# Transformer layer with gated recurrence, latent attention and convolutional feed-forward

A Trainium2 kernel in Tile, and a series of changes to it. Each change is traced through the code, then its result is given.

The kernel runs one layer over 1024 prompt columns and 128 sample columns, in three column groups of 384. `phase_b` computes the recurrent heads, `phase_c` the latent attention, `phase_d` the output projection with its norm, and `ffn` the convolved, gated feed-forward and the final norm. Most large products are three TensorE matmuls on `hi` and `lo` halves made by `split`, `wload` or an inline copy and subtraction, accumulated in PSUM and read out by VectorE or ScalarE. Background work is written as Python generators in `self.bg` and `self.slow`; `step` and `drain` decide where their instructions stand in the code. The framework derives waits from tile accesses, and tiles of one tag share `bufs` slots, taken at first write and freed after the last accessor.

## The inputs

The reference program's inputs, by name, type and shape:

~~~text
x_prompt: float32 [1, 1024, 1024]
x_sample: float32 [8, 16, 1024]
c_prompt: float32 [1, 1024]
c_sample: float32 [8, 1024]
cache_kv_latent: float32 [1, 8, 1024, 256]
cache_k_rope: float32 [1, 8, 1024, 64]
state_hgrn: float32 [1, 8, 4, 128, 128]
state_ffn_conv: float32 [1, 8, 2, 2816]
w_ada: float32 [1, 1024, 6144]
b_ada: float32 [1, 6144]
norm_mix_gain: float32 [1, 1024]
w_in: float32 [1, 1024, 2752]
hg_lb_logits: float32 [2, 512]
hg_norm_gain: float32 [1, 128]
mla_q_norm_gain: float32 [1, 384]
mla_kv_norm_gain: float32 [1, 256]
w_uq: float32 [1, 384, 768]
w_uk: float32 [1, 256, 4, 128]
w_uv: float32 [1, 256, 4, 128]
w_out: float32 [1, 1024, 1024]
norm_ffn_gain: float32 [1, 1024]
w_up: float32 [1, 1024, 5632]
conv_w: float32 [1, 3, 2816]
conv_b: float32 [1, 2816]
w_down: float32 [1, 2816, 1024]
final_norm_gain: float32 [1024]
~~~

## The kernel

This version passes the check below. Parts that the changes do not touch are left out, as marked.

~~~python
import math
from contextlib import ExitStack
from itertools import chain
import numpy as np
import concourse.bacc as bacc
import concourse.bass as bass
import concourse.tile as tile
from concourse import mybir
from concourse.bass_utils import run_bass_kernel_spmd
F32 = mybir.dt.float32
F32R = mybir.dt.float32r
U8 = mybir.dt.uint8
AF = mybir.ActivationFunctionType
ALU = mybir.AluOpType
AX = mybir.AxisListType
P = 128
DM = 1024
SEQ = 1024
NB = 8
DS = 16
NSMP = NB * DS
T = SEQ + NSMP
PAST = 1024
HH = 4
QL = 384
KVL = 256
ROPE = 64
DFF = 2816
NFF = DFF // P
EPS = 1e-6
SCALE = (128 + 64) ** -0.5
HSCALE = 128 ** -0.5
KT = DM // P
TG = 384
NTG = 3
NT = T // P
EXT = 2 + SEQ + NB * (DS + 2)
CV = EXT - 2
NEG = -3.0e38
SH1, SC1, G1, SH2, SC2, G2 = range(6)
ADA_BLOCKS = (
# ... lines 42 to 46 left out
V_BADA = 0
V_GMIX = 48
V_GFFN = 56
V_GFIN = 64
V_QG = 72
V_KVG = 75
V_HGG = 77
V_LB = 78
V_CW = 86
V_CB = 152
NV = 174
LEVELS = (0, 1, 2, 4, 8, 16)
def _masks():
# ... lines 60 to 62 left out
    for i, h in enumerate(LEVELS):
        if h == 0:
            ok = s[:, None] == t[None, :]
        else:
            ok = (
                (s[:, None] // (2 * h) == t[None, :] // (2 * h))
# ... lines 69 to 73 left out
def _rope_tables():
    half = ROPE // 2
    inv = (10000.0 ** (-np.arange(half) / half)).astype(np.float32)
    pos = np.concatenate([np.arange(SEQ), np.tile(PAST + np.arange(DS), NB)]).astype(np.float32)
    ang = (pos[None, :] * inv[:, None]).astype(np.float32)
    cos = np.cos(ang.astype(np.float64)).astype(np.float32)
    sin = np.sin(ang.astype(np.float64)).astype(np.float32)
    return np.tile(cos, (4, 1)), np.concatenate([-sin, sin, -sin, sin], 0)
def layout(i):
# ... lines 83 to 96 left out
    def unit(a):
        return a.reshape(a.shape[0] // P, P, a.shape[1]).transpose(1, 0, 2)
    def cols(a, o, n=P):
        return unit(a[:, o:o + n])
# ... lines 101 to 126 left out
    def ch(a):
        return a.reshape(-1, P).T
# ... lines 129 to 134 left out
    for j in range(4):
        for b in range(9):
            sel[32 * j + b, b] = 1
    bm = (np.arange(P)[:, None] // DS == np.arange(NB)[None, :]).astype(f)
    r["cst"] = c(np.concatenate([np.eye(P, dtype=f), np.ones((P, P), f), sel, bm], 1))
    r["msk"] = _masks()
    co, si = _rope_tables()
    r["rope"] = c(np.stack([co, si]))
    return r
OUTS = {
    "y": (KT, P, T),
# ... lines 146 to 148 left out
    "ss_o": (HH, P, NB, P),
    "cv_o": (P, NFF, 9, 2),
}
def unlayout(o):
    y = o["y"].reshape(DM, T).T
    lat = o["lat_o"].reshape(KVL, T).T
    kpe = o["kpe_o"].T
    cv = o["cv_o"].transpose(2, 3, 1, 0).reshape(9, 2, DFF)
    c = np.ascontiguousarray
    return (
        c(y[:SEQ]).reshape(1, SEQ, DM),
        c(y[SEQ:]).reshape(NB, DS, DM),
        c(lat[:SEQ]).reshape(1, 1, SEQ, KVL),
        c(kpe[:SEQ]).reshape(1, 1, SEQ, ROPE),
# ... lines 163 to 169 left out
class Layer:
    def __init__(self, tc, I, O, ctx):
        self.tc, self.nc, self.I, self.O = tc, tc.nc, I, O
        e = ctx.enter_context
        self.cp = e(tc.tile_pool(name="cp", bufs=1))
        self.wp = e(tc.tile_pool(name="wp", bufs=1))
        self.up = e(tc.tile_pool(name="up", bufs=1))
        self.pp = e(tc.tile_pool(name="pp", bufs=1, space=bass.MemoryType.PSUM))
        self.dp = e(tc.tile_pool(name="dp", bufs=1, space=bass.MemoryType.DRAM))
        self.n = 0
        self.lab = "k"
        self.bg, self.slow = [], []
    def name(self, s):
        self.n += 1
        import sys
        f = sys._getframe(2).f_code.co_name
        return f"{f}_{s}{self.n}"
    def u(self, shape=(P, T), dt=F32, s="u"):
        return self.up.tile(list(shape), dt, tag="u", bufs=24, name=self.name(s))
    def b(self, shape=(P, T), dt=F32, s="b"):
        return self.up.tile(list(shape), dt, tag="b", bufs=12, name=self.name(s))
    def s(self, shape, dt=F32):
        return self.up.tile(list(shape), dt, tag="s", bufs=6, name=self.name("s"))
    def t(self, n=1, k="t"):
        return self.up.tile([P, n], F32, tag="t", bufs=12, name=self.name(k))
    def ps(self, tag="mm"):
        return self.pp.tile([P, 512], F32, tag=tag, bufs=4, name=self.name(tag))
    def const(self, shape, dt=F32):
        return self.cp.tile(list(shape), dt, name=self.name("c"))
    def step(self, n):
        for _ in range(n):
            self.advance(self.bg)
        for _ in range(2):
            self.advance(self.slow)
    def advance(self, gens):
        for g in list(gens):
            if next(g, self) is self:
                gens.remove(g)
    def drain(self, gens=None):
        while gens or (gens is None and self.bg):
            self.advance(gens or self.bg)
    def wload(self, src, shape, eng=None, new=None):
        nc = self.nc
        w = new or self.w
        raw, hi, lo = w(shape), w(shape, F32R), w(shape, F32R)
        nc.sync.dma_start(raw, src)
        nc.scalar.copy(hi, raw)
        (eng or nc.gpsimd).tensor_sub(lo, raw, hi.bitcast(F32))
        return hi, lo
    def w(self, shape, dt=F32):
        return self.wp.tile(list(shape), dt, tag="w", bufs=7, name=self.name("w"))
    def split(self, hi, lo, raw):
        self.nc.scalar.copy(hi, raw)
        self.nc.vector.tensor_sub(lo, raw, hi.bitcast(F32))
    def mm3(self, out, w, x, start, stop):
        mm = self.nc.tensor.matmul
        mm(out, lhsT=w[0], rhs=x[0], start=start, stop=False)
        mm(out, lhsT=w[0], rhs=x[1], start=False, stop=False)
        mm(out, lhsT=w[1], rhs=x[0], start=False, stop=stop)
    def rstd(self, r, v, l):
        nc = self.nc
        nc.scalar.activation(l, v, AF.Ln)
        nc.scalar.activation(r, l, AF.Exp, scale=-0.5)
        nc.vector.tensor_mul(l, r, r)
        nc.vector.scalar_tensor_tensor(l, v, -0.5, l, op0=ALU.mult, op1=ALU.mult)
        nc.vector.scalar_tensor_tensor(r, l, 1.5, r, op0=ALU.add, op1=ALU.mult)
    def ms(self, v, sq, n, tag="bg"):
        nc = self.nc
        w = sq.shape[-1]
        for o in range(0, w, 512):
            m = min(512, w - o)
            p = self.ps(tag)
            nc.tensor.matmul(p[:, :m], lhsT=self.ones, rhs=sq[:, o:o + m], start=True, stop=True)
            nc.vector.tensor_scalar(v[:, o:o + m], p[:, :m], 1.0 / n, EPS, op0=ALU.mult, op1=ALU.add)
    def explog(self):
        self.tc.keep_in_program_order(self.nc.scalar.preload_act_table_set("natural_log_exp_and_others"))
    def constants(self):
# ... lines 247 to 254 left out
        ct = self.s([P, KT, 32])
        nc.sync.dma_start(ct, I["c"])
        nc.sync.dma_start(self.vec, I["vecs"])
        nc.sync.dma_start(cst, I["cst"])
        mf = self.s([P, len(LEVELS), 32])
        nc.sync.dma_start(mf, I["msk"])
        nc.vector.tensor_copy(self.msk, mf)
        sg = self.s([P, KT, 32])
        nc.scalar.activation(sg, ct, AF.Sigmoid)
        self.explog()
        nc.vector.tensor_mul(self.sc, ct, sg)
        V = self.vec
# ... lines 267 to 280 left out
        nc.vector.tensor_scalar(self.omlb, self.lb, -1.0, 1.0, op0=ALU.mult, op1=ALU.add)
    def ada_load(self, b, new=None):
        w = [(new or self.u)([P, 4, 256], s="wa") for _ in range(2)]
        for i in range(2):
            self.nc.sync.dma_start(w[i], self.I["w_ada"][b, :, 4 * i:4 * i + 4])
        return w
# ... lines 287 to 311 left out
    def ada_rest(self):
        for b in range(8, 24):
            w = self.ada_load(b, self.b)
            yield
            yield from self.ada(b, w)
    def smod(self, m, i):
        return self.mod[:, m, i, 1:9].unsqueeze(2).to_broadcast([P, NB, DS])
    def modulate(self, t, kt, sc, sh, lo, hi):
        nc = self.nc
        n = min(hi, SEQ)
        if n > lo:
            nc.scalar.activation(t[:, lo:n], t[:, lo:n], AF.Identity, bias=self.mod[:, sh, kt, 0:1], scale=self.mod[:, sc, kt, 0:1])
        if hi > SEQ:
            v = t[:, SEQ:T].rearrange("p (b t) -> p b t", t=DS)
            nc.vector.tensor_mul(v, v, self.smod(sc, kt))
            nc.vector.tensor_add(v, v, self.smod(sh, kt))
    def front(self):
# ... lines 329 to 333 left out
        def load(g):
            for kt in range(KT):
                nc.sync.dma_start(xs[kt][:, cs[g]], I["x"][kt, :, cs[g]])
        def stats(g):
            for kt in range(KT):
                self.sumsq(acc[:, cs[g]], xs[kt][:, cs[g]], kt == 0, nc.vector)
            self.ms(v[:, cs[g]], acc[:, cs[g]], DM, "mm")
            self.rstd(r[:, cs[g]], v[:, cs[g]], acc[:, cs[g]])
# ... lines 342 to 350 left out
        def prep(kt, g):
            x = xs[kt]
            nc.gpsimd.tensor_mul(x[:, cs[g]], x[:, cs[g]], r[:, cs[g]])
            self.modulate(x, kt, SC1, SH1, TG * g, TG * g + TG)
            self.split(h[kt][0][:, cs[g]], h[kt][1][:, cs[g]], x[:, cs[g]])
        def mult(kt, g):
            for i in range(2):
                self.mm3(banks[3 * i + g][:, :TG], (ws[i][0][:, kt], ws[i][1][:, kt]), (h[kt][0][:, cs[g]], h[kt][1][:, cs[g]]), kt == 0, kt == KT - 1)
# ... lines 359 to 383 left out
        return outs
    def unit(self, j, scale=None, steps=3, new=None):
        nc = self.nc
        w = self.wload(self.I["w_in"][j], [P, KT, P])
# ... lines 388 to 416 left out
    def hgrn(self, hd, hf, hg, hq, v):
# ... lines 418 to 433 left out
        A = self.s([P, NT, 32])
        AF_ = self.b([P, NT, P], s="AF")
        nc.gpsimd.memset(AF_, 0.0)
        for li, h in enumerate(LEVELS + (32,)):
# ... lines 438 to 440 left out
            else:
                X = self.b(s="X")
                def vw(a, i):
                    return a[:, :ns].rearrange("p (n two h) -> p n two h", two=2, h=h)[:, :, i]
# ... lines 445 to 482 left out
        X = self.b([P, 8, 2, 64], s="X")
        def half(a, i):
            return a[:, :SEQ].rearrange("p (j c t) -> p j c t", c=2, t=64)[:, :, i]
# ... lines 486 to 511 left out
        S = self.b([P, 8, P], s="S")
# ... lines 513 to 536 left out
        for o in range(0, NT, 4):
            m = min(4, NT - o)
            pb = self.ps("bg")
            for j in range(o, o + m):
                c = slice(P * (j - o), P * (j - o) + P)
                nc.tensor.matmul(pb[:, c], lhsT=v[:, j], rhs=AF_[:, j], start=True, stop=j == 0)
                if 0 < j < 8:
                    nc.tensor.matmul(pb[:, c], lhsT=S[:, j - 1], rhs=hq[:, P * j:P * j + P], start=False, stop=True)
                elif j == 8:
                    for b in range(NB):
                        nc.tensor.matmul(
# ... lines 548 to 553 left out
        vv, r = self.b(s="vv"), self.b(s="r")
        self.ms(vv, sq, P)
        yield
        self.rstd(r, vv, sq)
        nc.gpsimd.tensor_mul(gate, gate, ot)
        nc.vector.tensor_mul(ot, gate, r)
        nc.scalar.dma_start(self.mix[hd], ot)
        yield
    def phase_b(self):
        self.mix = [self.dp.tile([P, T], F32, name=self.name("mix")) for _ in range(8)]
        first = self.front()
        vs = [None] * HH
        for hd in range(HH):
            if hd == 0:
                hf, hg = first
            else:
                hf, hg = self.unit(3 * hd), self.unit(3 * hd + 1)
            hq = self.unit(3 * hd + 2, HSCALE)
            if hd % 2 == 0:
                vs[hd], vs[hd + 1] = self.vpair(hd // 2)
            self.drain()
            self.bg.append(self.hgrn(hd, hf, hg, hq, vs[hd]))
            if hd == 0:
                self.slow.append(self.ada_rest())
    def normed(self, tiles, g, n):
        nc, V = self.nc, self.vec
        acc, sq = self.b(s="acc"), self.b(s="sq")
        nc.scalar.activation(acc, tiles[0], AF.Square)
        for t in tiles[1:]:
            nc.scalar.activation(sq, t, AF.Square)
            nc.vector.tensor_add(acc, acc, sq)
        yield
        v, r = self.b(s="v"), sq
        self.ms(v, acc, n)
        yield
        self.rstd(r, v, acc)
        yield
        for i, t in enumerate(tiles):
            nc.vector.scalar_tensor_tensor(t, t, V[:, g + i:g + i + 1], r, op0=ALU.mult, op1=ALU.mult)
    def rope(self, t, new):
        nc = self.nc
        q = new(s="rq")
        for i in range(4):
            d, e = 32 * i, 32 * (i ^ 1)
            nc.sync.dma_start(q[d:d + 32], t[e:e + 32])
        yield
        yield
        nc.gpsimd.tensor_mul(t, t, self.cos)
        nc.vector.tensor_mul(q, q, self.sin)
        nc.vector.tensor_add(t, t, q)
        yield
        yield
    def latent_q(self, cq):
        yield from self.normed(cq, V_QG, QL)
        for t in cq:
            hi, lo = self.u(dt=F32R, s="cqh"), self.u(dt=F32R, s="cql")
            self.split(hi, lo, t)
            self.cqs.append((hi, lo))
            yield
    def latent_kv(self, lat):
        nc = self.nc
        yield from self.normed(lat, V_KVG, KVL)
        for j, t in enumerate(lat):
            nc.scalar.dma_start(self.O["lat_o"][j], t)
            hi, lo = self.b([P, SEQ], F32R, s="lh"), self.b([P, SEQ], F32R, s="ll")
            self.split(hi, lo, t[:, :SEQ])
            nc.gpsimd.tensor_copy(self.lat_s[:, j], t[:, SEQ:])
            self.lats.append((hi, lo))
            yield
    def rope_k(self, kp):
        nc = self.nc
        yield from self.rope(kp, self.b)
        nc.scalar.dma_start(self.O["kpe_o"], kp[:ROPE])
        self.kph, self.kpl = self.b([P, SEQ], F32R, s="kh"), self.b([P, SEQ], F32R, s="kl")
        self.split(self.kph, self.kpl, kp[:, :SEQ])
        nc.gpsimd.tensor_copy(self.kp_s, kp[:, SEQ:])
        yield
    def rope_q(self, h, rr):
        nc = self.nc
        yield from self.rope(rr, self.u)
        a, b = self.u([P, SEQ], F32R, s="qs"), self.u([P, SEQ], F32R, s="qs")
        nc.scalar.copy(a[:64], rr[:64, :SEQ])
        nc.vector.tensor_sub(a[64:], rr[:64, :SEQ], a[:64].bitcast(F32))
        nc.scalar.copy(b[64:], rr[64:, :SEQ])
        nc.vector.tensor_sub(b[:64], rr[64:, :SEQ], b[64:].bitcast(F32))
        self.qs[h], self.qs[h + 1] = a, b
        for j in range(2):
            src = rr[64 * j:64 * j + 64, SEQ:].rearrange("p (b t) -> p b t", t=DS)
            for d in range(2):
                nc.vector.tensor_copy(self.qp_s[64 * d:64 * d + 64, :, h + j], src)
        yield
    def mla_in(self):
        nc, I, V = self.nc, self.I, self.vec
        cq = [self.unit(12 + j, steps=4) for j in range(3)]
        kp = self.unit(17, steps=4)
        self.drain()
        self.smp = self.b([P, 7, P], s="smp")
        self.lat_s, self.kp_s, self.qn_s = self.smp[:, :2], self.smp[:, 2], self.smp[:, 3:]
        self.cqs, self.lats = [], []
        self.cos, self.sin = self.b(s="cos"), self.b(s="sin")
        nc.sync.dma_start(self.cos, I["rope"][0])
        nc.sync.dma_start(self.sin, I["rope"][1])
        self.bg.append(self.latent_q(cq))
        lat = [self.unit(15, steps=2, new=self.b)]
        self.drain()
        self.bg.append(self.rope_k(kp))
        lat.append(self.unit(16, steps=2, new=self.b))
        self.drain()
        self.bg.append(self.latent_kv(lat))
        self.q, self.qs = [None] * HH, [None] * HH
        self.qp_s = self.b([P, NB, HH, DS], s="qps")
        order = (4, 0, 1, 5, 2, 3)
        wq = {}
        for n, u in enumerate(order):
            if n % 2 == 0:
                pr = order[n:n + 2]
                raw, hi, lo = self.w([P, 2, 3, P]), self.w([P, 2, 3, P], F32R), self.w([P, 2, 3, P], F32R)
                for i, j in enumerate(pr):
                    nc.sync.dma_start(raw[:, i], I["w_uq"][:, j])
                self.split(hi, lo, raw)
                for i, j in enumerate(pr):
                    wq[j] = (hi[:, i], lo[:, i])
            if n == 3:
                self.wuk, self.wuv = [], []
                for a, m in ((self.wuk, "w_uk"), (self.wuv, "w_uv")):
                    raw, hi, lo = self.w([P, 2, 512]), self.u([P, 2, 512], F32R), self.u([P, 2, 512], F32R)
                    nc.sync.dma_start(raw, self.I[m])
                    self.split(hi, lo, raw)
                    a += [hi, lo]
            w = wq[u]
            if u < 4:
                hi, lo = self.u([P, SEQ], F32R, s="qh"), self.u([P, SEQ], F32R, s="ql")
                self.q[u] = (hi, lo)
            else:
                raw = self.u(s="qr")
            for g in range(NTG):
                c = slice(TG * g, TG * g + TG)
                p = self.ps()
                for k in range(3):
                    self.mm3(p[:, :TG], (w[0][:, k], w[1][:, k]), (self.cqs[k][0][:, c], self.cqs[k][1][:, c]), k == 0, k == 2)
                if u >= 4:
                    nc.scalar.copy(raw[:, c], p[:, :TG])
                else:
                    m = min(TG, SEQ - TG * g)
                    c = slice(TG * g, TG * g + m)
                    nc.scalar.copy(hi[:, c], p[:, :m])
                    nc.vector.tensor_sub(lo[:, c], p[:, :m], hi[:, c].bitcast(F32))
                    if m < TG:
                        nc.scalar.copy(self.qn_s[:, u], p[:, m:TG])
                self.step(1)
            if u >= 4:
                self.bg.append(self.rope_q(2 * (u - 4), raw))
        self.drain()
    def keys(self, pr):
        nc = self.nc
        K = []
        for h in (2 * pr, 2 * pr + 1):
            hi, lo = self.u([P, SEQ], F32R, s="Kh"), self.u([P, SEQ], F32R, s="Kl")
            for o in (0, 512):
                p = self.ps()
                for c in range(2):
                    w = [a[:, c, P * h:P * h + P] for a in self.wuk]
                    self.mm3(p, w, [a[:, o:o + 512] for a in self.lats[c]], c == 0, c == 1)
                nc.scalar.copy(hi[:, o:o + 512], p)
                nc.vector.tensor_sub(lo[:, o:o + 512], p, hi[:, o:o + 512].bitcast(F32))
            K.append((hi, lo))
        V = []
        for q in range(2):
            hi, lo = self.u([P, 4, 256], F32R, s="Vh"), self.u([P, 4, 256], F32R, s="Vl")
            for j in range(4):
                p = self.ps()
                o = 512 * q + P * j
                for c in range(2):
                    w = [a[:, c, 256 * pr:256 * pr + 256] for a in self.wuv]
                    self.mm3(p[:, :256], [a[:, o:o + P] for a in self.lats[c]], w, c == 0, c == 1)
                nc.scalar.copy(hi[:, j], p[:, :256])
                nc.vector.tensor_sub(lo[:, j], p[:, :256], hi[:, j].bitcast(F32))
            V.append((hi, lo))
        return K, V
    def softmax(self, pieces):
        nc = self.nc
        mx = []
        for p, _ in pieces:
            m = self.t()
            nc.vector.tensor_reduce(m, p, axis=AX.X, op=ALU.max)
            mx.append(m)
        m = mx[0]
        for o in mx[1:]:
# ... lines 742 to 780 left out
    def values(self, h, pj, Ps, V):
        nc = self.nc
        po = self.ps("bg")
        nk = 2 * pj + 2
        Ts = []
        for k in range(0, nk, 2):
            pb = self.ps("bg")
            last = k == nk - 2
            w = 384 if last else 512
            nc.tensor.transpose(pb[:, 0:128], Ps[0][:, P * k:P * k + P], self.ident)
            nc.tensor.transpose(pb[:, 128:256], Ps[1][:, P * k:P * k + P], self.ident)
            if not last:
                nc.tensor.transpose(pb[:, 256:384], Ps[0][:, P * k + P:P * k + 256], self.ident)
            nc.tensor.transpose(pb[:, w - 128:w], Ps[1][:, P * k + P:P * k + 256], self.ident)
            t = self.b([P, 2, 512], F32R, s="T")
            nc.scalar.copy(t[:, 0, :w], pb[:, :w])
            nc.vector.tensor_sub(t[:, 1, :w], pb[:, :w], t[:, 0, :w].bitcast(F32))
            Ts.append(t)
        for k in range(nk):
            vv = [a[:, k % 4, P * (h % 2):P * (h % 2) + P] for a in V[k // 4]]
            t = Ts[k // 2]
            if k == nk - 1:
                self.mm3(po[:, 128:256], vv, (t[:, 0, 256:384], t[:, 1, 256:384]), False, True)
            else:
                c = slice(256 * (k % 2), 256 * (k % 2) + 256)
                self.mm3(po[:, :256], vv, (t[:, 0, c], t[:, 1, c]), k == 0, False)
        o = self.s([P, 256])
        nc.scalar.copy(o, po[:, :256])
        nc.scalar.dma_start(self.mix[4 + h][:, 256 * pj:256 * pj + 256], o)
    def sample_mla(self):
# ... lines 811 to 826 left out
        for pr in range(NB // 2):
            bs = (2 * pr, 2 * pr + 1)
            lT, ln_ = [], []
            kp = self.u([P, PAST], s="kp")
            nc.sync.dma_start(kp, I["kpeT"][pr])
            for b in bs:
                a = [self.u([P, PAST], s="lT") for _ in range(2)]
                for c in range(2):
                    nc.sync.dma_start(a[c], I["latT"][b, :, c])
                lT.append(a)
            for b in bs:
                a = [self.u([P, 4, KVL], s="ln") for _ in range(2)]
                for c in range(2):
                    nc.sync.dma_start(a[c], I["lat"][b, :, 4 * c:4 * c + 4])
                ln_.append(a)
            pt = self.b([P, T], s="Ps")
            nc.gpsimd.memset(pt[:, PAST:], 0.0)
            def score(d, o, w):
                for j, b in enumerate(bs):
                    r = slice(64 * j, 64 * j + 64)
                    if o < PAST:
                        sl = slice(o, o + w)
                        k = [lT[j][c][:, sl] for c in range(2)] + [kp[r, sl]]
                    else:
                        sl = slice(DS * b, DS * b + DS)
                        k = [self.lat_s[:, c, sl] for c in range(2)] + [self.kp_s[r, sl]]
                    for c in range(2):
                        mm(d[r, :w], lhsT=ql[:, c, b], rhs=k[c], start=c == 0, stop=False, tile_position=(0, 64 * j))
                    mm(d[r, :w], lhsT=self.qp_s[r, b], rhs=k[2], start=False, stop=True, tile_position=(64 * j, 64 * j))
            new = self.s([P, DS])
            pb = self.ps("bg")
            score(pb, PAST, DS)
            nc.scalar.copy(new, pb[:, :DS])
            ps = []
            for o in (0, 512):
                ps.append(self.ps("bg"))
                score(ps[-1], o, 512)
                yield
            mx = [self.t() for _ in range(3)]
            for o, a in enumerate((ps[0], ps[1], new)):
                nc.vector.tensor_reduce(mx[o], a, axis=AX.X, op=ALU.max)
            nc.vector.tensor_max(mx[0], mx[0], mx[1])
# ... lines 869 to 872 left out
                nc.scalar.activation(pt[:, 512 * o:512 * o + 512], ps[o], AF.Exp, bias=mx[0], accum_out=ls[o])
            for j, b in enumerate(bs):
                r = slice(64 * j, 64 * j + 64)
                nc.scalar.activation(pt[r, PAST + DS * b:PAST + DS * b + DS], new[r], AF.Exp, bias=mx[0][r], accum_out=ls[2][r])
            nc.vector.tensor_add(ls[0], ls[0], ls[1])
            nc.vector.tensor_add(ls[0], ls[0], ls[2])
            nc.vector.reciprocal(ls[0], ls[0])
            nc.vector.tensor_scalar_mul(pt, pt, ls[0])
            yield
            yield
            yield
            PT = self.u([P, NT, P], s="PT")
            for o in range(0, NT, 4):
                m = min(4, NT - o)
                pb = self.ps("bg")
                for j in range(m):
                    nc.tensor.transpose(pb[:, P * j:P * j + P], pt[:, P * (o + j):P * (o + j) + P], self.ident)
                nc.scalar.copy(PT[:, o:o + m], pb[:, :P * m].rearrange("p (j t) -> p j t", t=P))
            yield
            po = self.ps("bg")
            for k in range(NT):
                for j in range(2):
                    rhs = ln if k == 8 else ln_[j][k // 4][:, k % 4]
                    mm(po[64 * j:64 * j + 64, :KVL], lhsT=PT[:, k, 64 * j:64 * j + 64], rhs=rhs, start=k == 0, stop=k == NT - 1, tile_position=(0, 64 * j))
            ol = self.s([P, KVL])
# ... lines 898 to 906 left out
        wv = self.u([P, 2, 512], s="wv")
        nc.sync.dma_start(wv, I["w_uv"])
        pb = self.ps("bg")
        for h in range(HH):
            for c in range(2):
                mm(pb[:, P * h:P * h + P], lhsT=wv[:, c, P * h:P * h + P], rhs=ql[:, c, :, h], start=c == 0, stop=c == 1)
        os_ = self.u([P, HH, P], s="os")
        nc.scalar.copy(os_, pb.rearrange("p (h t) -> p h t", t=P))
        for h in range(HH):
            nc.scalar.dma_start(self.mix[4 + h][:, SEQ:], os_[:, h])
        yield
    def phase_c(self):
        nc = self.nc
        self.mla_in()
        pend = None
        for pr in range(2):
            K, V = self.keys(pr)
            if pr == 1:
                self.bg.append(self.sample_mla())
            for i in range(2):
                h = 2 * pr + i
                for pj in range(4):
                    Ps = self.scores(h, pj, K[i])
                    if pend:
                        self.values(*pend)
                    pend = (h, pj, Ps, V)
                    self.step(2)
        self.values(*pend)
    def mixed(self, g):
        nc = self.nc
        ms = []
        for k in range(0, KT, 3):
            n = min(3, KT - k)
            raw, hi, lo = self.u([P, 3, TG], s="mr"), self.u([P, 3, TG], F32R, s="mh"), self.u([P, 3, TG], F32R, s="ml")
            for i in range(n):
                nc.sync.dma_start(raw[:, i], self.mix[k + i][:, TG * g:TG * g + TG])
            self.split(hi[:, :n], lo[:, :n], raw[:, :n])
            ms += [(hi[:, i], lo[:, i]) for i in range(n)]
        return ms
    def proj_out(self, g, ms):
        nc = self.nc
        c = slice(TG * g, TG * g + TG)
        acc = self.s([P, TG])
        for d in range(KT):
            w = self.wload(self.I["w_out"][d], [P, KT, P], nc.vector)
            p = self.ps()
            for k in range(KT):
                self.mm3(p[:, :TG], (w[0][:, k], w[1][:, k]), ms[k], k == 0, k == KT - 1)
            self.residual(self.x2[d], p, d, g, G1)
            self.sumsq(acc, self.x2[d][:, c], d == 0, nc.vector)
            self.step(2)
        return acc
    def sumsq(self, acc, x, first, eng=None):
        nc = self.nc
        eng = eng or nc.gpsimd
        if first:
            nc.scalar.activation(acc, x, AF.Square)
        else:
            sq = self.s([P, TG])
            nc.scalar.activation(sq, x, AF.Square)
            eng.tensor_add(acc, acc, sq)
    def norm2(self, g, acc):
        nc = self.nc
        c = slice(TG * g, TG * g + TG)
        r, v = self.s([P, TG]), self.s([P, TG])
        self.ms(v, acc, DM)
        yield
        self.rstd(r, v, acc)
        yield
        for d in range(KT):
            if d % 2 == 1:
                yield
            t = self.u([P, T], s="t")
            nc.gpsimd.tensor_mul(t[:, c], self.x2[d][:, c], r)
            self.modulate(t, d, SC2, SH2, TG * g, TG * g + TG)
            self.split(self.h2[d][0][:, c], self.h2[d][1][:, c], t[:, c])
    def phase_d(self):
        nc, I = self.nc, self.I
        self.x2 = [self.b(s="x2") for _ in range(KT)]
        for d in range(KT):
            nc.sync.dma_start(self.x2[d], I["x"][d])
        accs = [self.proj_out(g, self.mixed(g)) for g in range(2)]
        self.drain()
        ms = self.mixed(2)
        self.h2 = [(self.u(dt=F32R, s="h2h"), self.u(dt=F32R, s="h2l")) for _ in range(KT)]
        self.bg.append(chain(self.norm2(0, accs[0]), self.norm2(1, accs[1])))
        self.w0 = self.wload(I["w_up"][0, 0], [P, KT, P], nc.vector, self.b)
        acc = self.proj_out(2, ms)
        self.drain()
        self.bg.append(self.norm2(2, acc))
    def residual(self, x2, p, d, g, m):
        nc = self.nc
        lo = TG * g
        hi = min(lo + TG, SEQ)
        nc.vector.scalar_tensor_tensor(x2[:, lo:hi], p[:, :hi - lo], self.mod[:, m, d, 0:1], x2[:, lo:hi], op0=ALU.mult, op1=ALU.add)
        if hi - lo < TG:
            t = self.s([P, P])
            nc.vector.tensor_mul(t.rearrange("p (b t) -> p b t", t=DS), p[:, hi - lo:TG].rearrange("p (b t) -> p b t", t=DS), self.smod(m, d))
            nc.vector.tensor_add(x2[:, SEQ:], x2[:, SEQ:], t)
    def ffn(self):
        nc, I, V = self.nc, self.I, self.vec
        sin, sout = self.s([P, NFF, NB, 2]), self.s([P, NFF, 9, 2])
        nc.sync.dma_start(sin, I["st_c"])
        groups = [(q, 2) for q in range(0, NFF - 4, 2)] + [(NFF - 4, 4)]
        for q, GR in groups:
            gs = []
            ext, cv, wa, wv, gt, pv = {}, {}, {}, {}, {}, {}
            def up_a(j, gg):
                if j not in ext:
                    ext[j] = self.b([P, EXT], s="ext")
                    wa[j] = self.wload(I["w_up"][j, 0], [P, KT, P]) if j else self.w0
                    nc.gpsimd.memset(ext[j][:, :2], 0.0)
                    nc.gpsimd.tensor_copy(self.seqs(ext[j], 2)[:, :, :2], sin[:, j])
                for g in gg:
                    p = self.ps()
                    self.gemm(p, wa[j], g)
                    self.step(2)
                    lo, hi = TG * g, min(TG * g + TG, SEQ)
                    nc.scalar.copy(ext[j][:, 2 + lo:2 + hi], p[:, :hi - lo])
                    if hi - lo < TG:
                        nc.scalar.copy(self.seqs(ext[j], 2)[:, :, 2:], p[:, hi - lo:TG].rearrange("p (b t) -> p b t", t=DS))
            def conv(j):
                e = ext[j]
                nc.gpsimd.tensor_copy(sout[:, j, :8], e[:, SEQ:SEQ + 18 * 8].rearrange("p (n c) -> p n c", c=18)[:, :, :2])
                nc.gpsimd.tensor_copy(sout[:, j, 8], e[:, EXT - 2:])
                c = cv[j] = self.b([P, EXT], s="cv")
                w = [V[:, V_CW + NFF * i + j:V_CW + NFF * i + j + 1] for i in range(3)]
                nc.vector.tensor_scalar(c[:, :CV], e[:, :CV], w[0], V[:, V_CB + j:V_CB + j + 1], op0=ALU.mult, op1=ALU.add)
                for i in (1, 2):
                    nc.vector.scalar_tensor_tensor(c[:, :CV], e[:, i:i + CV], w[i], c[:, :CV], op0=ALU.mult, op1=ALU.add)
                nc.scalar.activation(c[:, :CV], c[:, :CV], AF.Gelu)
            def up_v(j, gg):
                if j not in wv:
                    wv[j] = self.wload(I["w_up"][j, 1], [P, KT, P])
                for g in gg:
                    pv[j, g] = self.ps()
                    self.gemm(pv[j, g], wv[j], g)
            def gate(j):
                t = self.b(s="g")
                c = cv[j]
                for g in range(NTG):
                    p = pv[j, g]
                    lo, hi = TG * g, min(TG * g + TG, SEQ)
                    nc.vector.tensor_mul(t[:, lo:hi], c[:, lo:hi], p[:, :hi - lo])
                    if hi - lo < TG:
                        nc.vector.tensor_mul(
                            t[:, SEQ:].rearrange("p (b t) -> p b t", t=DS),
                            self.seqs(c, 2)[:, :, :DS], p[:, hi - lo:TG].rearrange("p (b t) -> p b t", t=DS))
                gh, gl = self.u(dt=F32R, s="gh"), self.u(dt=F32R, s="gl")
                self.split(gh, gl, t)
                gs.append((gh, gl))
            js = range(q, q + GR)
            if q == 0:
                for j in js:
                    up_a(j, (0, 1))
                up_v(0, (0, 1))
                self.drain()
                for j in js:
                    up_a(j, (2,))
                    conv(j)
                up_v(0, (2,))
                gate(0)
                up_v(1, (0, 1, 2))
                gate(1)
            else:
                for j in js:
                    up_a(j, (0, 1, 2))
                    conv(j)
                    up_v(j, (0, 1, 2))
                    gate(j)
            end = q + GR == NFF
            ws = [self.wload(I["w_down"][j], [P, DM], nc.vector if end else None, self.u if j > q + 1 else None) for j in js]
            order = [(d, g) for g in (2, 0, 1) for d in range(KT)] if end else [(d, g) for d in range(KT) for g in range(NTG)]
            for d, g in order:
                c = slice(TG * g, TG * g + TG)
                p = self.ps("bg")
                for i in range(GR):
                    self.mm3(p[:, :TG], [a[:, P * d:P * d + P] for a in ws[i]], [a[:, c] for a in gs[i]], i == 0, i == GR - 1)
                self.residual(self.x2[d], p, d, g, G2)
                if end:
                    if d == 0:
                        acc = self.s([P, TG])
                    self.sumsq(acc, self.x2[d][:, c], d == 0, nc.vector)
                    if d == KT - 1:
                        if g == 2:
                            self.explog()
                        self.bg.append(self.final(g, acc))
                        if g == 1:
                            self.bg.reverse()
                    elif d in ((3, 5) if g == 1 else (3, 4, 5)):
                        self.step(1)
        self.drain()
        nc.scalar.dma_start(self.O["cv_o"], sout)
    def seqs(self, a, o):
        return a[:, SEQ + o:SEQ + o + NB * (DS + 2)].rearrange("p (b t) -> p b t", t=DS + 2)
    def gemm(self, p, w, g):
        c = slice(TG * g, TG * g + TG)
        for k in range(KT):
            self.mm3(p[:, :TG], (w[0][:, k], w[1][:, k]), [a[:, c] for a in self.h2[k]], k == 0, k == KT - 1)
    def final(self, g, acc):
        nc = self.nc
        c = slice(TG * g, TG * g + TG)
        v, r = self.s([P, TG]), self.s([P, TG])
        self.ms(v, acc, DM, "mm")
        yield
        self.rstd(r, v, acc)
        yield
        for d in range(KT):
            y = self.u([P, TG], s="y")
            gain = self.vec[:, V_GFIN + d:V_GFIN + d + 1]
            if g == 2 or d % 3 == 2:
                nc.gpsimd.tensor_mul(y, self.x2[d][:, c], r)
                nc.scalar.mul(y, y, gain)
            else:
                nc.vector.scalar_tensor_tensor(y, self.x2[d][:, c], gain, r, op0=ALU.mult, op1=ALU.mult)
            (nc.scalar if g == 1 else nc.sync).dma_start(self.O["y"][d, :, c], y)
        yield
def body(tc, I, O):
    with ExitStack() as ctx:
        L = Layer(tc, I, O, ctx)
        L.constants()
        L.phase_b()
        L.phase_c()
        L.phase_d()
        L.ffn()
def kernel(**inputs):
    arrays = layout(inputs)
    nc = bacc.Bacc("TRN2", target_bir_lowering=False, num_devices=1)
    I = {k: nc.dram_tensor(f"in_{k}", a.shape, mybir.dt.from_np(a.dtype), kind="ExternalInput").ap() for k, a in arrays.items()}
    O = {k: nc.dram_tensor(f"out_{k}", list(s), F32, kind="ExternalOutput").ap() for k, s in OUTS.items()}
    with tile.TileContext(nc) as tc:
        body(tc, I, O)
    r = run_bass_kernel_spmd(nc, [{f"in_{k}": a for k, a in arrays.items()}], core_ids=[0])
    return unlayout({k: r.results[0][f"out_{k}"] for k in OUTS})
~~~

## The check

Each version is built for the chip and then run in the instruction-level simulator with its race detector on. The run must end, and the outputs must be finite and agree with the reference within bounds. A version can fail by a data race (a PSUM bank conflict among them), a semaphore race, a deadlock, NaN or inf, wrong values, a read of memory that it has not written, or a refusal by the build. The simulator fills memory that was never written with NaN and refuses most reads of bytes that still belong to an earlier tile. Tile gives a tile its slot at its first write; tiles of one tag take their slots in the order in which the code first writes them, while other ready work may be reordered; a deadlock over slots is found when the kernel is built.

## Change 1, to the kernel above

~~~diff
--- before.py
+++ after.py
@@ -208,10 +208,9 @@
     def drain(self, gens=None):
         while gens or (gens is None and self.bg):
             self.advance(gens or self.bg)
-    def wload(self, src, shape, eng=None, new=None):
-        nc = self.nc
-        w = new or self.w
-        raw, hi, lo = w(shape), w(shape, F32R), w(shape, F32R)
+    def wload(self, src, shape, eng=None):
+        nc = self.nc
+        raw, hi, lo = self.w(shape), self.w(shape, F32R), self.w(shape, F32R)
         nc.sync.dma_start(raw, src)
         nc.scalar.copy(hi, raw)
         (eng or nc.gpsimd).tensor_sub(lo, raw, hi.bitcast(F32))
@@ -597,11 +596,9 @@
             d, e = 32 * i, 32 * (i ^ 1)
             nc.sync.dma_start(q[d:d + 32], t[e:e + 32])
         yield
-        yield
         nc.gpsimd.tensor_mul(t, t, self.cos)
         nc.vector.tensor_mul(q, q, self.sin)
         nc.vector.tensor_add(t, t, q)
-        yield
         yield
     def latent_q(self, cq):
         yield from self.normed(cq, V_QG, QL)
@@ -879,8 +876,6 @@
             nc.vector.reciprocal(ls[0], ls[0])
             nc.vector.tensor_scalar_mul(pt, pt, ls[0])
             yield
-            yield
-            yield
             PT = self.u([P, NT, P], s="PT")
             for o in range(0, NT, 4):
                 m = min(4, NT - o)
@@ -977,7 +972,7 @@
             if d % 2 == 1:
                 yield
             t = self.u([P, T], s="t")
-            nc.gpsimd.tensor_mul(t[:, c], self.x2[d][:, c], r)
+            nc.vector.tensor_mul(t[:, c], self.x2[d][:, c], r)
             self.modulate(t, d, SC2, SH2, TG * g, TG * g + TG)
             self.split(self.h2[d][0][:, c], self.h2[d][1][:, c], t[:, c])
     def phase_d(self):
@@ -990,7 +985,6 @@
         ms = self.mixed(2)
         self.h2 = [(self.u(dt=F32R, s="h2h"), self.u(dt=F32R, s="h2l")) for _ in range(KT)]
         self.bg.append(chain(self.norm2(0, accs[0]), self.norm2(1, accs[1])))
-        self.w0 = self.wload(I["w_up"][0, 0], [P, KT, P], nc.vector, self.b)
         acc = self.proj_out(2, ms)
         self.drain()
         self.bg.append(self.norm2(2, acc))
@@ -1007,14 +1001,14 @@
         nc, I, V = self.nc, self.I, self.vec
         sin, sout = self.s([P, NFF, NB, 2]), self.s([P, NFF, 9, 2])
         nc.sync.dma_start(sin, I["st_c"])
-        groups = [(q, 2) for q in range(0, NFF - 4, 2)] + [(NFF - 4, 4)]
-        for q, GR in groups:
+        GR = 2
+        for q in range(0, NFF, GR):
             gs = []
             ext, cv, wa, wv, gt, pv = {}, {}, {}, {}, {}, {}
             def up_a(j, gg):
                 if j not in ext:
                     ext[j] = self.b([P, EXT], s="ext")
-                    wa[j] = self.wload(I["w_up"][j, 0], [P, KT, P]) if j else self.w0
+                    wa[j] = self.wload(I["w_up"][j, 0], [P, KT, P])
                     nc.gpsimd.memset(ext[j][:, :2], 0.0)
                     nc.gpsimd.tensor_copy(self.seqs(ext[j], 2)[:, :, :2], sin[:, j])
                 for g in gg:
@@ -1074,8 +1068,8 @@
                     conv(j)
                     up_v(j, (0, 1, 2))
                     gate(j)
+            ws = [self.wload(I["w_down"][j], [P, DM]) for j in js]
             end = q + GR == NFF
-            ws = [self.wload(I["w_down"][j], [P, DM], nc.vector if end else None, self.u if j > q + 1 else None) for j in js]
             order = [(d, g) for g in (2, 0, 1) for d in range(KT)] if end else [(d, g) for d in range(KT) for g in range(NTG)]
             for d, g in order:
                 c = slice(TG * g, TG * g + TG)
@@ -1086,7 +1080,7 @@
                 if end:
                     if d == 0:
                         acc = self.s([P, TG])
-                    self.sumsq(acc, self.x2[d][:, c], d == 0, nc.vector)
+                    self.sumsq(acc, self.x2[d][:, c], d == 0, nc.vector if g == 1 else nc.gpsimd)
                     if d == KT - 1:
                         if g == 2:
                             self.explog()
@@ -1114,12 +1108,12 @@
         for d in range(KT):
             y = self.u([P, TG], s="y")
             gain = self.vec[:, V_GFIN + d:V_GFIN + d + 1]
-            if g == 2 or d % 3 == 2:
+            if d % 3 == 2:
                 nc.gpsimd.tensor_mul(y, self.x2[d][:, c], r)
                 nc.scalar.mul(y, y, gain)
             else:
                 nc.vector.scalar_tensor_tensor(y, self.x2[d][:, c], gain, r, op0=ALU.mult, op1=ALU.mult)
-            (nc.scalar if g == 1 else nc.sync).dma_start(self.O["y"][d, :, c], y)
+            nc.sync.dma_start(self.O["y"][d, :, c], y)
         yield
 def body(tc, I, O):
     with ExitStack() as ctx:
~~~

The change simplifies `wload`, drops the `w0` preload and several yields, uses pairs throughout `ffn`, and moves some work between engines and queues. Two things are to be checked: whether the first pass's tiles for `wa[0]`, `wa[1]` and `wv[0]` can all get `w` slots, and whether the last pass's `acc`, `v`, `r` and `sq` can always get `s` slots beside `sout`.

In the first pass `up_a(0, (0, 1))`, `up_a(1, (0, 1))` and `up_v(0, (0, 1))` each call `wload`, which takes `raw`, `hi` and `lo` from seven `w` slots. A `raw` is last read by its own `tensor_sub`. When `wv[0]` is loaded, `wa[0]` and `wa[1]` hold two slots each, and its three make seven. The next `wload` is in `up_v(1, (0, 1, 2))`, behind the group-2 `gemm` of all three weights. `norm2(2)` takes no `w` tile.

In the last pass the groups run 2, 0, 1. During group 0, `sout`, two accumulators and the `v` of `final(2)` hold four of six `s` slots. At `d` = 4 `sq` is a fifth; its `tensor_add` precedes the step that writes `r`, a sixth at most. `rstd` is the last user of the old accumulator and `v`. Group 1 has the same count for `final(0)`, whose `r` comes at `d` = 5. In the drain `final(1)` writes `v` beside `sout`, its `acc` and one `r`. Every first write finds a slot.

Verdict: it passes the check.

Result: the version passed the check.

## Change 2, on top of change 1

~~~diff
--- before.py
+++ after.py
@@ -189,7 +189,7 @@
     def b(self, shape=(P, T), dt=F32, s="b"):
         return self.up.tile(list(shape), dt, tag="b", bufs=12, name=self.name(s))
     def s(self, shape, dt=F32):
-        return self.up.tile(list(shape), dt, tag="s", bufs=6, name=self.name("s"))
+        return self.up.tile(list(shape), dt, tag="s", bufs=5, name=self.name("s"))
     def t(self, n=1, k="t"):
         return self.up.tile([P, n], F32, tag="t", bufs=12, name=self.name(k))
     def ps(self, tag="mm"):
@@ -984,7 +984,8 @@
         self.drain()
         ms = self.mixed(2)
         self.h2 = [(self.u(dt=F32R, s="h2h"), self.u(dt=F32R, s="h2l")) for _ in range(KT)]
-        self.bg.append(chain(self.norm2(0, accs[0]), self.norm2(1, accs[1])))
+        for g in range(2):
+            self.bg.append(self.norm2(g, accs[g]))
         acc = self.proj_out(2, ms)
         self.drain()
         self.bg.append(self.norm2(2, acc))
@@ -1070,7 +1071,7 @@
                     gate(j)
             ws = [self.wload(I["w_down"][j], [P, DM]) for j in js]
             end = q + GR == NFF
-            order = [(d, g) for g in (2, 0, 1) for d in range(KT)] if end else [(d, g) for d in range(KT) for g in range(NTG)]
+            order = [(d, g) for g in range(NTG) for d in range(KT)] if end else [(d, g) for d in range(KT) for g in range(NTG)]
             for d, g in order:
                 c = slice(TG * g, TG * g + TG)
                 p = self.ps("bg")
@@ -1080,14 +1081,10 @@
                 if end:
                     if d == 0:
                         acc = self.s([P, TG])
-                    self.sumsq(acc, self.x2[d][:, c], d == 0, nc.vector if g == 1 else nc.gpsimd)
+                    self.sumsq(acc, self.x2[d][:, c], d == 0, nc.vector if g == NTG - 1 else nc.gpsimd)
                     if d == KT - 1:
-                        if g == 2:
-                            self.explog()
                         self.bg.append(self.final(g, acc))
-                        if g == 1:
-                            self.bg.reverse()
-                    elif d in ((3, 5) if g == 1 else (3, 4, 5)):
+                    elif d > 2:
                         self.step(1)
         self.drain()
         nc.scalar.dma_start(self.O["cv_o"], sout)
~~~

The change cuts tag `s` to five slots, queues `norm2(0)` and `norm2(1)` as separate generators, and runs the last `ffn` pass in group order without `explog`. Two things are to be checked: whether every `r` and `v` of `norm2` gets an `s` slot while `accs` and `proj_out`'s `acc` are live, and whether `final`'s tiles get theirs beside `sout` and the next `acc`.

`accs[0]` and `accs[1]` wait for `norm2`, and `proj_out(2, ms)` writes a third `acc` at `d` = 0: three `s` slots. `self.step(2)` then advances `self.bg` twice. The first advance runs `self.ms(v, acc, DM)` in both generators, so two `v` tiles make five of five. The second enters `rstd` of group 0: `nc.scalar.activation(l, v, AF.Ln)` reuses the accumulator, and `nc.scalar.activation(r, l, AF.Exp, scale=-0.5)` first writes `r`, a sixth tile.

`accs[0]` and group 0's `v` are used again by the vector lines of `rstd` that follow `r`. `accs[1]` and its `v` wait for group 1's `r`, which is behind group 0's in first-write order. The third `acc` is completed only through the `t` of `residual` and the `sq` of `sumsq` from `d` = 1, later `s` tiles too. All five holders wait for the tile that waits for them.

In the last `ffn` pass `sout`, two accumulators, `v` and one of `sq`, `t` or `r` make five, so `final` fits. The circle in `phase_d` deadlocks the build.

Verdict: it deadlocks.

Result: the version deadlocked.

~~~text
DeadlockException: Deadlock detected!
Tile norm2_s1189_7658 (needed by I-7669, InstActivation from kernel.py::231) is waiting for a slot of tag 's' of pool 'up' (bufs=5); all of that tag's slots are held by norm2_s1190_7659, norm2_s1193_7664, proj_out_s1032_6833, proj_out_s1118_7303, proj_out_s1183_7621.
Tile proj_out_mm1238_7916 (needed by I-7917, InstMatmult from kernel.py::225) is waiting for a slot of tag 'mm' of pool 'pp' (bufs=4); all of that tag's slots are held by proj_out_mm1198_7684, proj_out_mm1210_7752, proj_out_mm1224_7830, proj_out_mm1232_7878.
[cut]
~~~

## Change 3, on top of change 1

~~~diff
--- before.py
+++ after.py
@@ -1,6 +1,5 @@
 import math
 from contextlib import ExitStack
-from itertools import chain
 import numpy as np
 import concourse.bacc as bacc
 import concourse.bass as bass
@@ -189,7 +188,7 @@
     def b(self, shape=(P, T), dt=F32, s="b"):
         return self.up.tile(list(shape), dt, tag="b", bufs=12, name=self.name(s))
     def s(self, shape, dt=F32):
-        return self.up.tile(list(shape), dt, tag="s", bufs=6, name=self.name("s"))
+        return self.up.tile(list(shape), dt, tag="s", bufs=5, name=self.name("s"))
     def t(self, n=1, k="t"):
         return self.up.tile([P, n], F32, tag="t", bufs=12, name=self.name(k))
     def ps(self, tag="mm"):
@@ -984,7 +983,8 @@
         self.drain()
         ms = self.mixed(2)
         self.h2 = [(self.u(dt=F32R, s="h2h"), self.u(dt=F32R, s="h2l")) for _ in range(KT)]
-        self.bg.append(chain(self.norm2(0, accs[0]), self.norm2(1, accs[1])))
+        for g in range(2):
+            self.bg.append(self.norm2(g, accs[g]))
         acc = self.proj_out(2, ms)
         self.drain()
         self.bg.append(self.norm2(2, acc))
@@ -1070,7 +1070,7 @@
                     gate(j)
             ws = [self.wload(I["w_down"][j], [P, DM]) for j in js]
             end = q + GR == NFF
-            order = [(d, g) for g in (2, 0, 1) for d in range(KT)] if end else [(d, g) for d in range(KT) for g in range(NTG)]
+            order = [(d, g) for g in range(NTG) for d in range(KT)] if end else [(d, g) for d in range(KT) for g in range(NTG)]
             for d, g in order:
                 c = slice(TG * g, TG * g + TG)
                 p = self.ps("bg")
@@ -1080,14 +1080,10 @@
                 if end:
                     if d == 0:
                         acc = self.s([P, TG])
-                    self.sumsq(acc, self.x2[d][:, c], d == 0, nc.vector if g == 1 else nc.gpsimd)
+                    self.sumsq(acc, self.x2[d][:, c], d == 0, nc.vector if g == NTG - 1 else nc.gpsimd)
                     if d == KT - 1:
-                        if g == 2:
-                            self.explog()
                         self.bg.append(self.final(g, acc))
-                        if g == 1:
-                            self.bg.reverse()
-                    elif d in ((3, 5) if g == 1 else (3, 4, 5)):
+                    elif d > 2:
                         self.step(1)
         self.drain()
         nc.scalar.dma_start(self.O["cv_o"], sout)
~~~

The change drops the `chain` import, gives tag `s` five slots, advances two `norm2` generators side by side, and reorders the last `ffn` pass. Two things are to be checked: whether the last pass's `acc`, `sq`, `v` and `r` fit the `s` slots beside `sout`, and whether both `norm2` generators can first write `r` while their `v` and all three accumulators are held.

In the last pass `sout` is held until its store. While group 1 is projected, the `acc` of group 0, the current `acc` and the `v` of `final(0)` bring the count to four. At `d` = 4 `sq` is a fifth, last read by its `tensor_add`; the step after it writes `r`, again a fifth. `rstd` then ends the old `acc` and `v`. In group 2 the `t` of `residual` is released before `sq` is written. This pass fits five slots.

In `phase_d` three accumulators are live once `proj_out(2, ms)` has done `d` = 0. The following `self.step(2)` advances both generators twice. After the first advance each has written its `v` in `self.ms(v, acc, DM)`: five of five held. In the second, group 0's `rstd` must first write `r`.

Its accumulator and `v` are needed by the `rstd` lines after `r`. Group 1's accumulator and `v` need an `r` that comes later in first-write order. The third accumulator needs the `t` and `sq` of `d` = 1, later still. No holder can be released before `r` gets a slot: a deadlock.

Verdict: it deadlocks.

Result: the version deadlocked.

~~~text
DeadlockException: Deadlock detected!
Tile norm2_s1189_7658 (needed by I-7669, InstActivation from kernel.py::230) is waiting for a slot of tag 's' of pool 'up' (bufs=5); all of that tag's slots are held by norm2_s1190_7659, norm2_s1193_7664, proj_out_s1032_6833, proj_out_s1118_7303, proj_out_s1183_7621.
Tile proj_out_mm1238_7916 (needed by I-7917, InstMatmult from kernel.py::224) is waiting for a slot of tag 'mm' of pool 'pp' (bufs=4); all of that tag's slots are held by proj_out_mm1198_7684, proj_out_mm1210_7752, proj_out_mm1224_7830, proj_out_mm1232_7878.
[cut]
~~~

## Change 4, on top of change 1

~~~diff
--- before.py
+++ after.py
@@ -1070,7 +1070,7 @@
                     gate(j)
             ws = [self.wload(I["w_down"][j], [P, DM]) for j in js]
             end = q + GR == NFF
-            order = [(d, g) for g in (2, 0, 1) for d in range(KT)] if end else [(d, g) for d in range(KT) for g in range(NTG)]
+            order = [(d, g) for g in range(NTG) for d in range(KT)] if end else [(d, g) for d in range(KT) for g in range(NTG)]
             for d, g in order:
                 c = slice(TG * g, TG * g + TG)
                 p = self.ps("bg")
@@ -1080,14 +1080,10 @@
                 if end:
                     if d == 0:
                         acc = self.s([P, TG])
-                    self.sumsq(acc, self.x2[d][:, c], d == 0, nc.vector if g == 1 else nc.gpsimd)
+                    self.sumsq(acc, self.x2[d][:, c], d == 0, nc.vector if g == NTG - 1 else nc.gpsimd)
                     if d == KT - 1:
-                        if g == 2:
-                            self.explog()
                         self.bg.append(self.final(g, acc))
-                        if g == 1:
-                            self.bg.reverse()
-                    elif d in ((3, 5) if g == 1 else (3, 4, 5)):
+                    elif d > 2:
                         self.step(1)
         self.drain()
         nc.scalar.dma_start(self.O["cv_o"], sout)
~~~

The change runs the last `ffn` pass in group order 0, 1, 2, steps the background at every `d` from 3 to 6, and removes `explog` and the list reversal. Two things are to be checked: whether `acc`, `sq`, `t`, `v` and `r` always find one of six `s` slots beside `sout`, and whether each `final(g, acc)` reads `x2` only after that group's residuals.

`sout` keeps one `s` slot until its store. In group 1 the step at `d` = 3 writes the `v` of `final(0)` beside `sout` and two accumulators: four. At `d` = 4 `sq` is a fifth, last read by its `tensor_add`, and then `r` is the fifth. `rstd` ends the old accumulator and `v`, leaving `sout`, `acc` and `r`. Group 2 adds `t`, whose last reader in `residual` precedes `sq`, so at `d` = 4 `t`, `sq` and `r` are the fifth in turn. The drain runs `final(2)` alone. The count is five, or six where `r` is written while `sq` is still held, and six slots hold that.

`self.bg.append(self.final(g, acc))` stands at `d == KT - 1`, after the eighth `residual` of that group. The reads of `self.x2[d][:, c]` come later in the code, and the framework orders them behind the vector writes of those columns. The next group writes other columns.

Dropping `explog` removes only a preload: the Trainium skill's page "ScalarE: Activation LUTs" states that a compiler pass puts a table load before every activation that needs one.

Verdict: it passes the check.

Result: the version passed the check.

## Change 5, on top of change 4

~~~diff
--- before.py
+++ after.py
@@ -1,6 +1,5 @@
 import math
 from contextlib import ExitStack
-from itertools import chain
 import numpy as np
 import concourse.bacc as bacc
 import concourse.bass as bass
@@ -189,7 +188,7 @@
     def b(self, shape=(P, T), dt=F32, s="b"):
         return self.up.tile(list(shape), dt, tag="b", bufs=12, name=self.name(s))
     def s(self, shape, dt=F32):
-        return self.up.tile(list(shape), dt, tag="s", bufs=6, name=self.name("s"))
+        return self.up.tile(list(shape), dt, tag="s", bufs=5, name=self.name("s"))
     def t(self, n=1, k="t"):
         return self.up.tile([P, n], F32, tag="t", bufs=12, name=self.name(k))
     def ps(self, tag="mm"):
@@ -589,9 +588,9 @@
         yield
         for i, t in enumerate(tiles):
             nc.vector.scalar_tensor_tensor(t, t, V[:, g + i:g + i + 1], r, op0=ALU.mult, op1=ALU.mult)
-    def rope(self, t, new):
-        nc = self.nc
-        q = new(s="rq")
+    def rope(self, t):
+        nc = self.nc
+        q = self.b(s="rq")
         for i in range(4):
             d, e = 32 * i, 32 * (i ^ 1)
             nc.sync.dma_start(q[d:d + 32], t[e:e + 32])
@@ -619,7 +618,7 @@
             yield
     def rope_k(self, kp):
         nc = self.nc
-        yield from self.rope(kp, self.b)
+        yield from self.rope(kp)
         nc.scalar.dma_start(self.O["kpe_o"], kp[:ROPE])
         self.kph, self.kpl = self.b([P, SEQ], F32R, s="kh"), self.b([P, SEQ], F32R, s="kl")
         self.split(self.kph, self.kpl, kp[:, :SEQ])
@@ -627,7 +626,7 @@
         yield
     def rope_q(self, h, rr):
         nc = self.nc
-        yield from self.rope(rr, self.u)
+        yield from self.rope(rr)
         a, b = self.u([P, SEQ], F32R, s="qs"), self.u([P, SEQ], F32R, s="qs")
         nc.scalar.copy(a[:64], rr[:64, :SEQ])
         nc.vector.tensor_sub(a[64:], rr[:64, :SEQ], a[:64].bitcast(F32))
@@ -670,13 +669,6 @@
                 self.split(hi, lo, raw)
                 for i, j in enumerate(pr):
                     wq[j] = (hi[:, i], lo[:, i])
-            if n == 3:
-                self.wuk, self.wuv = [], []
-                for a, m in ((self.wuk, "w_uk"), (self.wuv, "w_uv")):
-                    raw, hi, lo = self.w([P, 2, 512]), self.u([P, 2, 512], F32R), self.u([P, 2, 512], F32R)
-                    nc.sync.dma_start(raw, self.I[m])
-                    self.split(hi, lo, raw)
-                    a += [hi, lo]
             w = wq[u]
             if u < 4:
                 hi, lo = self.u([P, SEQ], F32R, s="qh"), self.u([P, SEQ], F32R, s="ql")
@@ -913,6 +905,12 @@
     def phase_c(self):
         nc = self.nc
         self.mla_in()
+        self.wuk, self.wuv = [], []
+        for a, n in ((self.wuk, "w_uk"), (self.wuv, "w_uv")):
+            raw, hi, lo = self.w([P, 2, 512]), self.u([P, 2, 512], F32R), self.u([P, 2, 512], F32R)
+            nc.sync.dma_start(raw, self.I[n])
+            self.split(hi, lo, raw)
+            a += [hi, lo]
         pend = None
         for pr in range(2):
             K, V = self.keys(pr)
@@ -925,7 +923,7 @@
                     if pend:
                         self.values(*pend)
                     pend = (h, pj, Ps, V)
-                    self.step(2)
+                    self.step(1)
         self.values(*pend)
     def mixed(self, g):
         nc = self.nc
@@ -943,13 +941,13 @@
         c = slice(TG * g, TG * g + TG)
         acc = self.s([P, TG])
         for d in range(KT):
-            w = self.wload(self.I["w_out"][d], [P, KT, P], nc.vector)
+            w = self.wload(self.I["w_out"][d], [P, KT, P])
             p = self.ps()
             for k in range(KT):
                 self.mm3(p[:, :TG], (w[0][:, k], w[1][:, k]), ms[k], k == 0, k == KT - 1)
             self.residual(self.x2[d], p, d, g, G1)
-            self.sumsq(acc, self.x2[d][:, c], d == 0, nc.vector)
-            self.step(2)
+            self.sumsq(acc, self.x2[d][:, c], d == 0)
+            self.step(1)
         return acc
     def sumsq(self, acc, x, first, eng=None):
         nc = self.nc
@@ -965,12 +963,8 @@
         c = slice(TG * g, TG * g + TG)
         r, v = self.s([P, TG]), self.s([P, TG])
         self.ms(v, acc, DM)
-        yield
         self.rstd(r, v, acc)
-        yield
         for d in range(KT):
-            if d % 2 == 1:
-                yield
             t = self.u([P, T], s="t")
             nc.vector.tensor_mul(t[:, c], self.x2[d][:, c], r)
             self.modulate(t, d, SC2, SH2, TG * g, TG * g + TG)
@@ -984,10 +978,9 @@
         self.drain()
         ms = self.mixed(2)
         self.h2 = [(self.u(dt=F32R, s="h2h"), self.u(dt=F32R, s="h2l")) for _ in range(KT)]
-        self.bg.append(chain(self.norm2(0, accs[0]), self.norm2(1, accs[1])))
-        acc = self.proj_out(2, ms)
-        self.drain()
-        self.bg.append(self.norm2(2, acc))
+        for g in range(2):
+            self.norm2(g, accs[g])
+        self.norm2(2, self.proj_out(2, ms))
     def residual(self, x2, p, d, g, m):
         nc = self.nc
         lo = TG * g
@@ -1014,7 +1007,6 @@
                 for g in gg:
                     p = self.ps()
                     self.gemm(p, wa[j], g)
-                    self.step(2)
                     lo, hi = TG * g, min(TG * g + TG, SEQ)
                     nc.scalar.copy(ext[j][:, 2 + lo:2 + hi], p[:, :hi - lo])
                     if hi - lo < TG:
@@ -1054,7 +1046,6 @@
                 for j in js:
                     up_a(j, (0, 1))
                 up_v(0, (0, 1))
-                self.drain()
                 for j in js:
                     up_a(j, (2,))
                     conv(j)
@@ -1080,12 +1071,9 @@
                 if end:
                     if d == 0:
                         acc = self.s([P, TG])
-                    self.sumsq(acc, self.x2[d][:, c], d == 0, nc.vector if g == NTG - 1 else nc.gpsimd)
+                    self.sumsq(acc, self.x2[d][:, c], d == 0)
                     if d == KT - 1:
-                        self.bg.append(self.final(g, acc))
-                    elif d > 2:
-                        self.step(1)
-        self.drain()
+                        self.final(g, acc)
         nc.scalar.dma_start(self.O["cv_o"], sout)
     def seqs(self, a, o):
         return a[:, SEQ + o:SEQ + o + NB * (DS + 2)].rearrange("p (b t) -> p b t", t=DS + 2)
@@ -1104,12 +1092,12 @@
         for d in range(KT):
             y = self.u([P, TG], s="y")
             gain = self.vec[:, V_GFIN + d:V_GFIN + d + 1]
-            if d % 3 == 2:
+            if g == 2 or d % 3 == 2:
                 nc.gpsimd.tensor_mul(y, self.x2[d][:, c], r)
                 nc.scalar.mul(y, y, gain)
             else:
                 nc.vector.scalar_tensor_tensor(y, self.x2[d][:, c], gain, r, op0=ALU.mult, op1=ALU.mult)
-            nc.sync.dma_start(self.O["y"][d, :, c], y)
+            (nc.scalar if g == 1 else nc.sync).dma_start(self.O["y"][d, :, c], y)
         yield
 def body(tc, I, O):
     with ExitStack() as ctx:
~~~

The change replaces much background stepping with direct calls to `norm2` and `final`, cuts tag `s` to five slots, moves `rq` to tag `b`, and loads `wuk` and `wuv` after `mla_in`. Two things are to be checked: whether `rq` always gets a `b` slot beside the tiles live in `mla_in`, and whether `final`'s body executes for every group so that `O["y"]` is written.

`rope` takes `rq` from tag `b`, twelve slots. While `rope_q(0, raw)` runs, `self.smp`, `self.cos`, `self.sin`, `self.kph` and `self.kpl` hold five, and `latent_kv` holds its second `lat` tile and four halves; `rq` is the eleventh. For `rope_q(2, raw)`, `self.qp_s` stands in place of that `lat` tile, again eleven. The first `rq` is last read by `nc.vector.tensor_add(t, t, q)` in its generator's second advance, long before the second generator is appended.

The diff removes every `yield` from `norm2`, so its direct calls run its body. `final` keeps three: after `self.ms(v, acc, DM, "mm")`, after `self.rstd(r, v, acc)` and at its end. It is still a generator function, and `self.final(g, acc)` only creates a generator. The object is neither appended to `self.bg` nor advanced.

For all three groups no statement of `final` executes, and its `dma_start` is the only printed writer of `O["y"]`. That memory keeps the simulator's NaN fill, and `unlayout` takes the first two outputs wholly from `o["y"]`.

Verdict: it produces NaN or inf.

Result: the version produced NaN or inf.

~~~text
output 0 (1, 1024, 1024): relative error nan (under 2e-2 is asked for); farthest at (0, 0, 0): nan for -0.027319278568029404; 1048576 of 1048576 elements are not finite
output 1 (8, 16, 1024): relative error nan (under 2e-2 is asked for); farthest at (0, 0, 0): nan for 4.507950782775879; 131072 of 131072 elements are not finite
output 2 (1, 1, 1024, 256): relative error 4.867e-07 (under 2e-2 is asked for); farthest at (0, 0, 942, 129): 10.179299354553223 for 10.179309844970703
output 3 (1, 1, 1024, 64): relative error 4.864e-07 (under 2e-2 is asked for); farthest at (0, 0, 730, 19): 4.029813766479492 for 4.029804706573486
output 4 (1, 1, 4, 128, 128): relative error 2.086e-06 (under 2e-2 is asked for); farthest at (0, 0, 1, 29, 50): 4.0471014976501465 for 4.047133445739746
[cut]
~~~
